# A change to a kernel

A Trainium2 kernel in raw Bass. Each change is traced through the code before it is run; then its result is given, and at the end why.

## The inputs

From the reference program:

~~~python
D_MODEL = 1024
BATCH = 1
SEQ = 512
DEPTH = 2
N_MIXERS = 2
SSM_GROUP = 16
SSM_GROUPS = D_MODEL // SSM_GROUP
SSM_STATE = 64
DT_MIN = 1e-3
DT_MAX = 1e-1
SSM_C_STD = 0.5
SB_HEADS = 16
SB_HEAD_DIM = D_MODEL // SB_HEADS
Q_BLOCK = 128
FFN_HIDDEN = -(-8 * D_MODEL // (3 * 256)) * 256
DEEPNORM_ALPHA = (2 * DEPTH) ** 0.25
DEEPNORM_BETA = (8 * DEPTH) ** -0.25
LN_EPS = 1e-5
N_SSM_LAYERS = (DEPTH + 1) // 2
N_SB_LAYERS = DEPTH // 2
A_GROUPS = 8
A_GROUP_DIM = 64
A_WIDTH = A_GROUPS * A_GROUP_DIM
A_CHUNK = 128
B_HEADS = 8
B_HEAD_DIM = 64
B_WIDTH = B_HEADS * B_HEAD_DIM
B_BRANCHES = ((128, 1), (512, 4), (2048, 16))
B_BLOCK = 128
C_HEADS = 4
C_DK = 128
C_DV = 256
C_GATE_RANK = 16
C_TAU = 16.0
C_CHUNK = 64
D_FF = 2816
CONV_W = 3
EPS = 1e-6
NEG = -1e30
N_EVEN = (DEPTH + 1) // 2
N_ODD = DEPTH // 2
EVEN_IN = 2 * A_WIDTH + 3 * B_WIDTH
ODD_IN = 2 * C_HEADS * C_DK + 2 * C_HEADS * C_DV + C_GATE_RANK
_drawn_inputs = setup_inputs
def setup_inputs(seed=0):
    out = dict(first_inputs(seed))
    for name, value in second_inputs(seed + 1).items():
        if name != "x":
            out[name + "_2"] = value
    return out
def setup_inputs(seed=0):
    import zlib
    import numpy as np
    out = dict(_drawn_inputs(seed))
    spreads = {}
    factors = {'ssm_a_re': 8.0,
     'ev_a_ln_g_2': 3.069,
     'ev_a_ln_b_2': 8.0,
     'ev_q_g_2': 8.0,
     'ev_k_g_2': 8.0,
     'ffn_conv_b_2': 6.837}
    for name, (base, spread) in spreads.items():
        noise = np.random.default_rng([zlib.crc32(name.encode()), seed]).standard_normal(out[name].shape)
        drawn = base * np.exp(spread * noise) if base else spread * noise
        out[name] = __import__('jax').numpy.asarray(drawn.astype(out[name].dtype))
    for name, factor in factors.items():
        out[name] = (out[name] * factor).astype(out[name].dtype)
    return out
~~~

## The kernel

This version passes the check below. Parts that the changes do not touch are left out, as marked.

~~~python
import math
from contextlib import ExitStack
import concourse.bass as bass
from concourse import mybir
ALU = mybir.AluOpType
ACT = mybir.ActivationFunctionType
AX = mybir.AxisListType
F32 = mybir.dt.float32
F32R = mybir.dt.float32r
I32 = mybir.dt.int32
P = 128
SEQ = 512
D = 1024
DC = D // P
# ... lines 15 to 17 left out
DEPTH = 2
ALPHA = (2 * DEPTH) ** 0.25
LN_EPS = 1e-5
RMS_EPS = 1e-6
GROUPS, GH, GP = 64, 16, 64
PAIRS = GROUPS // 2
TAU = 8
NCH = SEQ // TAU
LAGS = TAU + 1
# ... lines 27 to 39 left out
KB = 1024
# ... lines 41 to 69 left out
def build_blocks(nc, t, out):
    ST = plan_stages()
    run = list(ST)
    with ExitStack() as ctx:
# ... lines 74 to 78 left out
        def at(name, shape, offset, dtype=F32):
            return nc.alloc_sbuf_tensor_at(name, shape, dtype, offset=offset)
        def new(name, shape, dtype=F32):
# ... lines 82 to 84 left out
            here = top[0]
# ... lines 86 to 91 left out
        bank = [psum[:, i, :] for i in range(8)]
# ... lines 93 to 95 left out
        xhi, xhi_at = new("x_hi", [P, DC, SEQ], F32R)
        xlo, _ = new("x_lo", [P, DC, SEQ], F32R)
        res, res_at = new("residual", [P, DC, SEQ])
        hhi, hid_at = new("hidden_hi", [P, FC, SEQ], F32R)
        hlo, _ = new("hidden_lo", [P, FC, SEQ], F32R)
        tmp_a, tmp_at = new("tmp_a", [P, 2, SEQ])
# ... lines 102 to 111 left out
        marks, _ = new("marks", [P, 16])
# ... lines 113 to 126 left out
        d_bc, _ = new("d_rows", [P, 512])
        prm_st = at("param_rows", [NROW, P], wst_at + 12 * KB)
        conv_st = at("conv_rows", [CROW, 2, P], wst_at + 12 * KB + 512)
        small_st = at("small_rows", [SROW, P], wst_at + 12 * KB + 1536)
# ... lines 131 to 142 stand in the diff
        states = at("states", [P, NCH + 1, 2, PAIRS], whi_at)
        seg_pow = at("segment_powers", [P, 2, SEGS, 2, PAIRS], hid_at + 68 * KB)
        s_tmp = at("state_tmp", [P, SEGS * (SEGS - 1) // 2 * 2 * PAIRS], tmp_at)
        a_st = at("a_stage", [PAIRS, 3, 2 * GP], whi_at + 24 * KB)
        dt_st = at("dt_stage", [PAIRS, 2], whi_at + 26 * KB - 512)
        sp_ = at("ssm_scalars", [P, 24, PAIRS], whi_at + 26 * KB)
        lam = at("lam_powers", [P, 2, LAGS, PAIRS], whi_at + 29 * KB)
        ki = at("exp_bits", [P, PAIRS], whi_at + 29 * KB + 2304 + 256, I32)
        ll = at("lam_step", [P, 2, 2, PAIRS], whi_at + 17 * KB + 512)
        lam_neg = at("lam_powers_neg", [P, 2, LAGS, PAIRS], whi_at + 20 * KB)
        lam_rev = at("lam_powers_down", [P, 2, TAU, PAIRS], whi_at + 18 * KB)
        bt = at("b_cols", [P, 2, GH, PAIRS], wst_at)
        ct = at("c_cols", [P, 2, PAIRS, GH], wst_at + 4 * KB)
        bb = at("b_bar", [P, 2, 2 * GH, PAIRS], wst_at + 8 * KB)
        l_tmp = at("lam_tmp", [P, 2, GH, PAIRS], tmp_at)
        y_gelu = at("y_gelu", [P, 4, SEQ], tmp_at)
        x_perm = at("x_by_group", [P, 32, TAU, GH], hid_at)
# ... lines 160 to 165 left out
        drop = at("drop", [P, 2, STICK], tmp_at)
        keep = at("keep", [P, 2, STICK], hid_at + 76 * KB)
        lnp = at("ln_part", [P, STICK], tmp_at + 10 * KB)
        drop_sum = at("drop_sums", [P, 3 * P], hid_at + 86 * KB)
        after, _ = new("mask_after", [P, P])
# ... lines 171 to 226 left out
        part_done, evac_done = sem("part_done"), sem("evac_done")
# ... lines 228 to 236 left out
        w_ready, pool_link, k_done, k_copied, toe_zero, toe_ready, toe_last = (
            sem(n) for n in "w_ready pool_link k_done k_copied toe_zero toe_ready toe_last".split())
        s_in, s_copied, tr_x, xhi_done, xd_ready, scan_done = (
            sem(n) for n in "s_in s_copied tr_x xhi_done xd_ready scan_done".split())
        y_done, y_copied, tr_y, gelu_done = (sem(n) for n in "y_done y_copied tr_y gelu_done".split())
        x_ready, x_permuted = sem("x_ready"), sem("x_permuted")
# ... lines 243 to 270 left out
        def linker(eng, s):
            count = [0]
            def link(ins):
                count[0] += 1
                ins.then_inc(s, 1)
                eng.wait_ge(s, count[0])
# ... lines 277 to 286 left out
        def tile_source(name, i, half, first=0):
# ... lines 288 to 307 left out
        def tile_view(w, name, half):
            if "down" in name:
                return w[:, half, 0:DOWN_K * P].rearrange("p (k n) -> p k n", k=DOWN_K)
            return w[:, half, :].rearrange("p (k n) -> p k n", k=DC)
# ... lines 312 to 319 stand in the diff
            sp.dma_start(a_st[:, 1, :], t["ssm_a_im"][0].rearrange("(j g) p -> j (g p)", g=2)).then_inc(ld_a, 16)
            sp.dma_start(dt_st[:, :], t["ssm_log_dt"][0].rearrange("(j g) -> j g", g=2)).then_inc(ld_a, 16)
            for ri, name in enumerate(("ssm_b_re", "ssm_b_im")):
                sp.dma_start(b_st[:, ri, :], t[name][0].rearrange("(j g) p h -> j (g p h)", g=2)).then_inc(ld_b, 16)
            xv = t["x"][0].rearrange("(c s) (hf f) -> hf c s f", s=TAU, hf=2)
            for hf in range(2):
                sp.dma_start(xnat[hf * 64:hf * 64 + 64, :, :], xv[hf]).then_inc(ld_x, 16)
            for ri, name in enumerate(("ssm_c_re", "ssm_c_im")):
# ... lines 328 to 330 left out
            for hf in range(2):
                sp.dma_start(d_bc[hf * 64:hf * 64 + 64, :],
                             t["ssm_d"][:, hf * 512:hf * 512 + 512].to_broadcast([64, 512])).then_inc(ld_d, 16)
# ... lines 334 to 347 left out
            sp.wait_ge(w_ready, 8)
            sp.wait_ge(prm_copied, 1)
            sp.wait_ge(k_done, 4)
            sp.wait_ge(k_copied, 4)
            sp.wait_ge(toe_zero, 1)
# ... lines 353 to 370 left out
        def _(pool):
# ... lines 372 to 377 left out
                                    pattern=[[1, P]], channel_multiplier=-1).then_inc(consts, 1)
            link(nc.gpsimd.memset(up_to[:, :], 1.0))
            nc.gpsimd.affine_select(out=up_to[:, :], in_=up_to[:, :], compare_op=ALU.is_ge, fill=0.0, base=0,
                                    pattern=[[-1, P]], channel_multiplier=1).then_inc(consts, 1)
# ... lines 382 to 388 stand in the diff
            shape = [P, 4, LAGS, GH]
            def still():
                nc.gpsimd.tensor_tensor(pool_pad[:, :], one_col[:, :], one_col[:, :], ALU.mult)
            with pool.Fori(0, PAIRS // 4) as i:
                js = bass.ds(i * 4, 4)
                l4, neg4 = ([x[:, ri, :, js].rearrange("p k j -> p j k").unsqueeze(3).to_broadcast(shape) for ri in range(2)]
                            for x in (lam, lam_neg))
                c4 = [ct[:, ri, js, :].unsqueeze(2).to_broadcast(shape) for ri in range(2)]
# ... lines 397 to 408 left out
                nc.gpsimd.tensor_tensor(wi, wi, w_tmp[:, :, :, :], ALU.add).then_inc(w_ready, 1)
                pool.wait_ge(w_ready, i + 1)
            pool.wait_ge(toe_zero, 1)
            pool.wait_ge(k_copied, 4)
            for s in range(TOE_POOL, TAU):
# ... lines 414 to 424 left out
            def deviation_sums(n):
                pool.wait_ge(evac_done, chunk_done(n, 1))
                sum_link(nc.gpsimd.tensor_tensor(acc, res[:, 0, :], res[:, 1, :], ALU.add))
                pool.wait_ge(shift_done, n + 1)
                for c in range(1, DC - 1):
                    if c < 4:
                        pool.wait_ge(ln_shifted, n * DC + c + 1)
                    else:
                        pool.wait_ge(evac_done, chunk_done(n, c))
# ... lines 434 to 441 left out
            def square_sums(n):
                for c in range(DC - 1):
                    pool.wait_ge(evac_done, chunk_done(n, c))
# ... lines 445 to 452 left out
            pool.wait_ge(evac_done, ST["k"].evac1)
# ... lines 454 to 461 left out
            pool.wait_ge(evac_done, ST["v"].evac1)
# ... lines 463 to 479 left out
            pool.wait_ge(x_ready, 5 * DC)
# ... lines 481 to 496 left out
            pool.wait_ge(evac_done, ST["ev_vb"].evac1)
# ... lines 498 to 502 left out
            for c in range(4):
                nc.gpsimd.tensor_copy(xhi[:, c, :], u_f[:, c, :]).then_inc(gm_hi, 1)
                pool.wait_ge(gm_hi, c + 1)
                nc.gpsimd.tensor_tensor(xlo[:, c, :], u_f[:, c, :], xhi[:, c, :].bitcast(F32), ALU.subtract).then_inc(gm_ready, 1)
# ... lines 507 to 509 left out
            pool.wait_ge(x_ready, 7 * DC)
# ... lines 511 to 518 left out
            nc.gpsimd.tensor_tensor(wga_lo[:, :, :], wga[:, :, :], wga_hi[:, :, :].bitcast(F32), ALU.subtract).then_inc(wga_ready, 1)
            square_sums(7)
        @block.tensor
        def _(pe):
# ... lines 523 to 549 left out
            for b in range(8):
# ... lines 551 to 556 left out
                for n in range(8):
                    g = b * 8 + n
                    hf = g // 32
                    rows = x_perm[hf * 64:hf * 64 + 64, g % 32, :, :].rearrange("p s h -> p (s h)")
                    mm = nc.tensor.transpose(bank[b][:, n * NCH:(n + 1) * NCH], rows,
                                             ident[hf * 64:hf * 64 + 64, hf * 64:hf * 64 + 64])
                mm.then_inc(tr_u, 1)
            def x_features(f, b):
                hf = f // 4
                for s in range(TAU):
                    mm = nc.tensor.transpose(bank[b][:, s * NCH:(s + 1) * NCH],
                                             xnat[hf * 64:hf * 64 + 64, s, (f % 4) * P:(f % 4 + 1) * P],
                                             ident[hf * 64:hf * 64 + 64, hf * 64:hf * 64 + 64])
# ... lines 570 to 582 left out
            def state_inputs(n):
# ... lines 584 to 586 left out
                for jj in range(4):
                    for ri in range(2):
                        for half in range(2):
                            mm = nc.tensor.matmul(bank[4 + n % 2][half * 64:half * 64 + 64, (jj * 2 + ri) * NCH:(jj * 2 + ri + 1) * NCH],
# ... lines 591 to 637 stand in the diff
                wh, wl = tile_view(whi, name, half), tile_view(wlo, name, half)
                for k in range(kn):
                    hi, lo = wh[:, k, col:col + P], wl[:, k, col:col + P]
                    nc.tensor.matmul(dst, hi, xh[:, k0 + k, :], start=(start and k == 0), stop=False)
                    nc.tensor.matmul(dst, hi, xl[:, k0 + k, :], start=False, stop=False)
                    mm = nc.tensor.matmul(dst, lo, xh[:, k0 + k, :], start=False, stop=(stop and k == kn - 1))
                return mm
            def feature_stage(name, xh, xl, ready, shift_of=None):
                st = ST[name]
                def bank_free(i, b):
                    if st.evacs == 2:
                        pe.wait_ge(evac_done, i * 2 + (st.evac0 + b % 2 - 1))
                    else:
                        pe.wait_ge(evac_done, i * 4 + (st.evac0 + b - 3))
                pe.wait_ge(evac_done, st.evac0)
# ... lines 653 to 677 left out
            def down_stage(name, shift_of=None):
                st = ST[name]
                pe.wait_ge(evac_done, st.evac0)
                def units2(i):
                    for u in range(2):
                        pe.wait_ge(evac_done, i * 2 + (st.evac0 + u - 1))
# ... lines 684 to 704 left out
            def norm(n):
# ... lines 706 to 714 left out
                pe.wait_ge(evac_done, chunk_done(n, DC - 1))
                nc.tensor.matmul(bank[5], ones_mean[:, :], res[:, DC - 1, :], start=False, stop=True).then_inc(ln_sums, 1)
# ... lines 717 to 719 left out
            def token_stage(name, xh, xl):
                st = ST[name]
                pe.wait_ge(evac_done, st.evac0)
                with pe.Fori(0, st.iters) as i:
                    for half in range(2):
                        pe.wait_ge(wlo_done, i * 2 + (st.it0 * 2 + half + 1))
                        wh, wl = tile_view(whi, name, half), tile_view(wlo, name, half)
                        for n in range(TT):
                            pe.wait_ge(evac_done, i * 8 + (st.evac0 + 4 * half + n - 7))
                            dst = bank[4 * half + n][:, 0:256]
# ... lines 730 to 735 left out
            def stick_attention():
                pe.wait_ge(evac_done, ST["v"].evac1 - 4)
# ... lines 738 to 755 left out
                def sums(hd, h):
# ... lines 757 to 760 left out
                    for c0, c1 in ((0, 512), (512, 1024), (1024, 1280)):
                        mm = nc.tensor.matmul(flat[:, c0:c1], up_to[:, :], sp[:, c0:c1], start=True, stop=(c0 == 0),
                                              skip_group_check=True)
# ... lines 764 to 769 left out
                    for to, c0, c1 in ((REST[1] + P, 2 * P, 3 * P), (REST[0] + P, 0, 2 * P)):
                        mm = nc.tensor.matmul(flat[:, to:to + c1 - c0], ones[:, :], drop_sum[:, c0:c1], start=False, stop=True,
                                              skip_group_check=True)
                    mm.then_inc(cs_done, 1)
                def mix(hd, h, pair):
# ... lines 775 to 778 left out
                    dst = bank[7][half:half + 64, :]
# ... lines 780 to 801 left out
            def even_tables():
                pe.wait_ge(evac_done, ST["ev_v"].evac1)
# ... lines 804 to 811 left out
            def gated_mlp():
                pe.wait_ge(ws_ready, 8)
                pe.wait_ge(vn_ready, TT)
                for c in range(4):
                    if c == 3:
                        pe.wait_ge(evac_done, ST["ev_qk"].evac1)
                    for gi in range(2):
                        g = 2 * c + gi
                        dst = gm_bank[c][gi * 64:gi * 64 + 64, :]
# ... lines 821 to 832 left out
            def dilated_attention():
                pe.wait_ge(gm_copied, 4)
                pe.wait_ge(tables, 1)
                pe.wait_ge(evac_done, ST["ev_vb"].evac1)
# ... lines 837 to 886 left out
            def linear_attention():
                pe.wait_ge(evac_done, ST["od_r"].evac1)
# ... lines 889 to 914 left out
                def outputs(h):
# ... lines 916 to 918 left out
                    for dv in range(2):
                        dst = bank[4 + 2 * (h % 2) + dv]
# ... lines 921 to 944 left out
            for name in run:
# ... lines 946 to 990 left out
                elif name in ("cdown0", "cdown1"):
# ... lines 992 to 994 left out
                    else:
                        pe.wait_ge(evac_done, ST[name].evac1)
# ... lines 997 to 1008 left out
                elif name == "od_v":
                    pe.wait_ge(la_lin, GLA_HEADS)
                    token_stage(name, xhi, xlo)
                elif name == "od_r":
                    feature_stage(name, xhi, xlo, lambda k: (x_ready, 6 * DC + k + 1))
                    linear_attention()
                elif name == "od_out":
                    feature_stage(name, xhi, xlo, lambda k: (go_ready, k + 1))
                    norm(7)
        @block.scalar
        def _(act):
            act.wait_ge(tr_c, 4)
            for ri in range(2):
                for n in range(8):
                    src = bank[3 + 2 * ri + n // 4][:, (n % 4) * P:(n % 4 + 1) * P].rearrange(
                        "p (j g h) -> p j g h", g=2, h=GH)
                    for gi in range(2):
                        half = slice(gi * 64, gi * 64 + 64)
                        ins = nc.scalar.copy(ct[half, ri, n * 4:(n + 1) * 4, :], src[half, :, gi, :])
                    ins.then_inc(c_copied, 1)
            act.wait_ge(tr_prm, 1)
            nc.scalar.copy(prm[:, :], bank[7][:, 0:small0 + SROW]).then_inc(prm_copied, 1)
            act.wait_ge(trig_in, 1)
            nc.scalar.activation(sp_[:, 8, :], sp_[:, 6, :], ACT.Sin).then_inc(trig_out, 1)
            nc.scalar.activation(sp_[:, 9, :], sp_[:, 7, :], ACT.Sin).then_inc(trig_out, 1)
            for b in range(8):
                act.wait_ge(tr_u, b + 1)
                nc.scalar.copy(uu[:, b * 8:(b + 1) * 8, :],
# ... lines 1037 to 1043 stand in the diff
            def copy_states(n):
                act.wait_ge(s_in, n + 1)
                src = bank[4 + n % 2][:, :].rearrange("p (j r c) -> p r c j", j=4, r=2)
                dst = states[:, 1:NCH + 1, :, n * 4:(n + 1) * 4].rearrange("p c r j -> p r c j")
                nc.scalar.copy(dst, src).then_inc(s_copied, 1)
            for n in range(8):
                if n >= 2:
                    act.wait_ge(s_in, n - 1)
                for ri in range(2):
                    act.wait_ge(tr_v, 2 * n + ri + 4)
                    nc.scalar.copy(vt[n % 2][:, ri, :, :],
                                   bank[2 * (n % 2) + ri][:, :].rearrange("p (j n) -> p j n", j=4)).then_inc(vt_copied, 1)
                if n > 0:
                    copy_states(n - 1)
# ... lines 1058 to 1067 stand in the diff
                if n >= 4:
                    act.wait_ge(hid_ready, n - 3)
                nc.scalar.activation(y_gelu[:, n % 4, :].rearrange("p (c s) -> p s c", s=TAU),
                                     bank[n][:, :].rearrange("p (s c) -> p s c", s=TAU),
                                     ACT.Gelu_apprx_tanh).then_inc(gelu_done, 1)
            def split(it, half, wait_parts):
                act.wait_ge(w_landed[half], it * 16 + 16)
                if wait_parts is not None:
                    act.wait_ge(part_done, wait_parts)
                nc.scalar.copy(whi[:, half, :], wst[:, half, :]).then_inc(whi_done, 1)
# ... lines 1078 to 1089 left out
            def gate_stage(name, func):
                st = ST[name]
                def body(i, split_next):
                    split_next(0)
                    for u in range(2):
                        act.wait_ge(part_done, i * 4 + (st.part0 + u + 1))
                        act.wait_ge(evac_done, i * 2 + (st.evac0 + u - 1))
# ... lines 1097 to 1111 left out
            def layer_norm(n, affine):
                act.wait_ge(ln_sums, 2 * n + 1)
                nc.scalar.activation(mean_sq, bank[5], ACT.Square).then_inc(ln_m2, 1)
                nc.scalar.copy(mean, bank[5]).then_inc(ln_m2, 1)
# ... lines 1116 to 1119 left out
                for c in range(DC + 1):
                    if c < DC:
                        act.wait_ge(ln_n, n * DC + c + 1)
                        g, b = (prm[:, col + c:col + c + 1] for col in affine)
                        if n < 3:
                            nc.scalar.activation(xhi[:, c, :], res[:, c, :], ACT.Identity, bias=b, scale=g).then_inc(ln_hi, 1)
                        nc.scalar.activation(res[:, c, :], res[:, c, :], ACT.Identity, bias=b, scale=g).then_inc(ln_a, 1)
                    if n == 3 and c > 0:
# ... lines 1128 to 1130 left out
                        nc.scalar.activation(sq[:, (c - 1) % 2, :], res[:, c - 1, :], ACT.Square).then_inc(ln_sq, 1)
            def rms_norm(n):
                if n > 4:
                    m = sq_count(n)
                    act.wait_ge(evac_done, chunk_done(n, DC - 1))
                    act.wait_ge(ln_sq_used, m)
                    nc.scalar.activation(sq[:, 0, :], res[:, DC - 1, :], ACT.Square).then_inc(ln_sq, 1)
# ... lines 1138 to 1141 left out
                for c in range(DC):
                    act.wait_ge(rms_t, (n - 4) * DC + c + 1)
                    nc.scalar.copy(xhi[:, c, :], tmp_c[:, c % 2, :]).then_inc(ln_hi, 1)
# ... lines 1145 to 1147 left out
            def stick_attention():
# ... lines 1149 to 1152 left out
                def soft(hd, h, first=False):
# ... lines 1154 to 1162 left out
                    nc.scalar.copy(keep[:, hd % 2, :], z).then_inc(z_copied, 1)
# ... lines 1164 to 1178 left out
            def feature_stage(name, func, dst):
                st = ST[name]
                def body(i, split_next):
                    for half in range(2):
                        for u in range(2):
                            n = 2 * half + u
                            act.wait_ge(part_done, i * 4 + (st.part0 + n + 1))
                            nc.scalar.activation(dst[:, bass.ds(i * 4 + n, 1), :], bank[n].unsqueeze(1), func).then_inc(evac_done, 1)
                        split_next(half)
                stage_loop(name, body)
            def token_stage(name, func, dst):
                st = ST[name]
                def body(i, split_next):
                    for half in range(2):
                        for n in range(TT):
                            act.wait_ge(part_done, i * 8 + (st.part0 + 4 * half + n + 1))
                            nc.scalar.activation(dst[:, n, bass.ds(i * 512 + half * 256, 256)], bank[4 * half + n][:, 0:256],
                                                 func).then_inc(evac_done, 1)
                        split_next(half)
                stage_loop(name, body)
            def conv_stage(name):
                st = ST[name]
                layer = int(name[-1])
                def body(i, split_next):
                    split_next(0)
                    for u in range(2):
                        act.wait_ge(part_done, i * 4 + (st.part0 + u + 1))
                        act.wait_ge(evac_done, i * 2 + (st.evac0 + u - 1))
# ... lines 1207 to 1213 left out
            def even_tables():
                for n in range(2):
                    act.wait_ge(ws_tr, n + 1)
                    nc.scalar.copy(ws_t[:, 4 * n:4 * n + 4, :], bank[5 + n].rearrange("p (g s) -> p g s", g=4)).then_inc(ws_copied, 1)
# ... lines 1218 to 1221 left out
            def head_norms():
                act.wait_ge(evac_done, ST["ev_qk"].evac1)
# ... lines 1224 to 1233 left out
            def dilated_attention():
# ... lines 1235 to 1245 left out
                def copy_turned(h):
                    act.wait_ge(tr_p, h + 1)
                    act.wait_ge(pv_done, h + 1)
                    nc.scalar.copy(prob_t[:, :], psum[:, 4:7, :].rearrange("p b n -> p (b n)")[:, 0:STICK]).then_inc(pt_copied, 1)
# ... lines 1250 to 1278 left out
            def linear_attention():
# ... lines 1280 to 1290 left out
                for h in range(GLA_HEADS):
                    for dv in range(2):
                        m = 2 * h + dv
                        act.wait_ge(go_done, m + 1)
                        nc.scalar.copy(go[:, m, :], bank[4 + m % 4]).then_inc(go_copied, 1)
# ... lines 1296 to 1307 left out
            act.wait_ge(y_done, 8)
# ... lines 1309 to 1313 left out
            for name in run:
# ... lines 1315 to 1355 left out
                elif name == "od_q":
                    split_stage(name)
                    act.wait_ge(ga_done, 1)
                    nc.scalar.copy(ga_t[:, :], bank[4]).then_inc(ga_copied, 1)
# ... lines 1360 to 1375 left out
                elif name in ("cdown0", "cdown1"):
# ... lines 1377 to 1380 left out
                    else:
                        split_stage(name)
                        for n in range(2 * TT):
# ... lines 1384 to 1386 left out
                            nc.scalar.copy(out_t[:, n // 2, 512:1024], bank[n]).then_inc(go_link, 1)
# ... lines 1388 to 1397 left out
        def _(dve):
# ... lines 1399 to 1411 left out
            V.memset(marks[:, 0:1], 0.0).then_inc(evac_done, 4)
            for n, primed in enumerate((lw_done, o_ready, vt_copied, pt_copied, b_ready, pv_done, o_done, tr_v, sc_done, z_copied)):
                V.memset(marks[:, n + 1:n + 2], 0.0).then_inc(primed, 3 if primed is tr_v else 1)
# ... lines 1415 to 1418 left out
            V.tensor_copy(a_st[:, 2, :].rearrange("j (g p) -> j g p", g=2),
                          dt_st[:, :].unsqueeze(2).to_broadcast([PAIRS, 2, GP])).then_inc(a_rows, 1)
            dve.wait_ge(ld_x, 32)
            V.tensor_copy(x_perm[:, :, :, :], xnat[:, :, :].rearrange("p s (g h) -> p g s h", h=GH)).then_inc(x_permuted, 1)
# ... lines 1423 to 1457 left out
            for ri in range(2):
                V.tensor_copy(bt[:, ri, :, :], bank[1 + ri][:, :].rearrange("p (h j) -> p h j", h=GH)).then_inc(b_copied, 1)
# ... lines 1460 to 1464 left out
            def cmul(o, a, b, tmp):
# ... lines 1466 to 1469 left out
                tt(o[0], o[0], tmp[0], ALU.subtract)
# ... lines 1471 to 1477 left out
            for k in range(TAU):
                V.tensor_copy(lam_rev[:, :, k, :], lam[:, :, TAU - 1 - k, :])
            V.tensor_copy(ll[:, 0, :, :], lam[:, 0, TAU:TAU + 1, :].to_broadcast([P, 2, PAIRS]))
            V.tensor_copy(ll[:, 1, 0, :], lam[:, 1, TAU, :])
            V.tensor_scalar(lam_neg[:, :, :, :], lam[:, :, :, :], -1.0, 0.0, ALU.mult, ALU.add)
            V.tensor_scalar(ll[:, 1, 1, :], lam[:, 1, TAU, :], -1.0, 0.0, ALU.mult, ALU.add).then_inc(lam_ready, 1)
# ... lines 1484 to 1494 left out
            tt(s(14), s(14), s(15), ALU.subtract)
            tt(s(17), s(14), s(12), ALU.mult)
            cmul([bb[:, ri, 0:GH, :] for ri in range(2)], [bt[:, ri, :, :] for ri in range(2)],
# ... lines 1498 to 1509 stand in the diff
                    n = i * 2 + buf
                    js = bass.ds(i * 8 + buf * 4, 4)
                    lv = [lam_rev[:, ri, :, js].rearrange("p k j -> p j k").unsqueeze(3).to_broadcast(shape)
                          for ri in range(2)]
                    bv = [bb[:, ri, 0:GH, js].rearrange("p h j -> p j h").unsqueeze(2).to_broadcast(shape) for ri in range(2)]
                    o = [v_buf[:, buf, ri, :, :].rearrange("p j (k h) -> p j k h", k=TAU) for ri in range(2)]
# ... lines 1516 to 1521 left out
                    V.tensor_tensor(o[0], o[0], v_tmp[:, 0], ALU.subtract)
# ... lines 1523 to 1535 left out
            scan(V.memset(states[:, 0, :, :], 0.0))
# ... lines 1537 to 1557 left out
            V.memset(marks[:, 11:12], 0.0).then_inc(scan_done, 1)
            dve.wait_ge(xd_ready, 1)
            def put_gelu(n):
# ... lines 1561 to 1564 left out
                V.tensor_tensor(hlo[:, f, :], y_gelu[:, n % 4, :], hhi[:, f, :].bitcast(F32), ALU.subtract).then_inc(hid_ready, 1)
            for b in range(8):
                dve.wait_ge(y_done, b + 1)
                y = xnat[:, :, (b // 2) * P:(b // 2 + 1) * P].rearrange("p s (g h) -> p g s h", g=8)[:, b % 2::2, :, :]
                V.tensor_tensor(y, bank[b][:, :].rearrange("p (g s h) -> p g s h", g=4, s=TAU), y, ALU.add).then_inc(y_copied, 1)
            def split(it, half):
                dve.wait_ge(whi_done, it * 2 + half + 1)
                V.tensor_tensor(wlo[:, half, :], wst[:, half, :], whi[:, half, :].bitcast(F32),
                                ALU.subtract).then_inc(wlo_done, 1)
# ... lines 1574 to 1588 left out
            def put_hidden(src, m, count):
                V.tensor_copy(hhi[:, bass.ds(m, 1), :], src).then_inc(zhi_done, 1)
                dve.wait_ge(zhi_done, count)
                V.tensor_tensor(hlo[:, bass.ds(m, 1), :], src, hhi[:, bass.ds(m, 1), :].bitcast(F32),
                                ALU.subtract).then_inc(hid_ready, 1)
            def gate_stage(name, m0):
                st = ST[name]
                def body(i, split_next):
                    split_next(0)
                    for u in range(2):
                        dve.wait_ge(part_done, i * 4 + (st.part0 + u + 3))
                        dve.wait_ge(act_out, i * 2 + (st.pair0 - DC + u + 1))
                        V.tensor_tensor(tmp_b[:, u, :], bank[2 + u][:, :], tmp_a[:, u, :], ALU.mult).then_inc(evac_done, 1)
                        dve.wait_ge(evac_done, i * 2 + (st.evac0 + u + 1))
                        put_hidden(tmp_b[:, u:u + 1, :], i * 2 + (m0 + u), i * 2 + (st.pair0 + u + 1))
                    split_next(1)
# ... lines 1605 to 1611 stand in the diff
            def square(n, c):
                if c < 4:
                    dve.wait_ge(ln_shifted, n * DC + c + 1)
                else:
                    dve.wait_ge(evac_done, chunk_done(n, c))
                if c == DC - 1:
                    dve.wait_ge(acc_link, acc_count(n - 1) + 3)
                V.tensor_tensor(dev_slot[c], res[:, c, :], res[:, c, :], ALU.mult).then_inc(dev_sq, 1)
            def shift(n):
                dve.wait_ge(shift_done, n + 1)
                dve.wait_ge(evac_done, chunk_done(n, 3))
                for c in range(DC):
                    V.scalar_tensor_tensor(res[:, c, :], bank[4], -1.0 / (2 * P * (1.0 if c < 4 else ALPHA)), res[:, c, :],
                                           ALU.mult, ALU.add).then_inc(ln_shifted, 1)
                    if 1 <= c <= 4:
# ... lines 1627 to 1633 stand in the diff
                    dve.wait_ge(part_done, st.part0 + c + 1)
                    if n < 4 and c >= 4:
                        dve.wait_ge(ln_shifted, n * DC + c + 1)
                    residual(bank[c % 4], c, n)
# ... lines 1638 to 1643 left out
            def down_stage(name, n=None):
# ... lines 1645 to 1655 left out
                looped = st.iters // 2 if n is not None and n < 4 else st.iters - 2
# ... lines 1657 to 1659 left out
                if n is not None and n < 4:
# ... lines 1661 to 1670 left out
            def pass_split(n):
                dve.wait_ge(acc_link, acc_count(n))
                V.memset(marks[:, 15:16], 0.0).then_inc(wlo_done, 1)
            def norm(n):
                dve.wait_ge(ln_m2, 2 * n + 1)
                dve.wait_ge(ln_sums, 2 * n + 2)
                V.tensor_tensor(variance, bank[6], mean_sq, ALU.subtract).then_inc(ln_var, 1)
                dve.wait_ge(ln_m2, 2 * n + 2)
                def centre(c):
                    V.tensor_tensor(res[:, c, :], res[:, c, :], mean, ALU.subtract).then_inc(ln_xc, 1)
# ... lines 1681 to 1683 left out
                for c in range(DC + 2):
                    if c < DC:
# ... lines 1686 to 1689 left out
                        V.tensor_tensor(res[:, c, :], res[:, c, :], rstd_ln, ALU.mult).then_inc(ln_n, 1)
# ... lines 1691 to 1694 left out
                    if n < 3 and c >= 2:
                        m = c - 2
                        dve.wait_ge(ln_a, n * DC + m + 1)
                        V.tensor_tensor(xlo[:, m, :], res[:, m, :], xhi[:, m, :].bitcast(F32), ALU.subtract).then_inc(x_ready, 1)
            def copy_stage(name, dst, scale):
                st = ST[name]
                def body(i, split_next):
                    for half in range(2):
                        for u in range(2):
                            n = 2 * half + u
                            dve.wait_ge(part_done, i * 4 + (st.part0 + n + 1))
                            V.tensor_scalar(dst[:, bass.ds(i * 4 + n, 1), :], bank[n].unsqueeze(1), scale, 0.0,
                                            ALU.mult, ALU.add).then_inc(evac_done, 1)
                        split_next(half)
                stage_loop(name, body)
            def token_stage(name, dst, hold=False):
                st = ST[name]
                def body(i, split_next):
                    for half in range(2):
                        for n in range(TT):
                            dve.wait_ge(part_done, i * 8 + (st.part0 + 4 * half + n + 1))
                            V.tensor_copy(dst[:, n, bass.ds(i * 512 + half * 256, 256)],
                                          bank[4 * half + n][:, 0:256]).then_inc(evac_done, 1)
# ... lines 1718 to 1720 left out
            def stick_attention():
# ... lines 1722 to 1734 left out
                def log_weights(hd, h):
                    for part in range(2):
                        dve.wait_ge(cs_done, h * 2 + (part + 1))
                        w = keep[:, hd % 2, STICK_PARTS[part]]
                        V.tensor_tensor(w, w, cs[:, STICK_PARTS[part]], ALU.subtract).then_inc(lw_done, 1)
                def put_pair(p):
                    dve.wait_ge(o_done, p * 2 + 3)
                    V.tensor_copy(hhi[:, bass.ds(p, 1), :], bank[7].unsqueeze(1)).then_inc(o_hi, 1)
                    dve.wait_ge(o_hi, p + 1)
                    V.tensor_tensor(hlo[:, bass.ds(p, 1), :], bank[7].unsqueeze(1), hhi[:, bass.ds(p, 1), :].bitcast(F32),
                                    ALU.subtract).then_inc(o_ready, 1)
# ... lines 1746 to 1756 left out
            def rms(n, gcol):
                dve.wait_ge(act_link, 2 * n + 2)
                first = (n - 4) * DC
                for c in range(DC + 1):
                    if 2 <= c < DC:
                        dve.wait_ge(x_ready, n * DC + c - 1)
# ... lines 1763 to 1767 left out
                    if c >= 1:
                        m = c - 1
                        dve.wait_ge(ln_hi, 3 * DC + first + m + 1)
                        V.tensor_tensor(xlo[:, m, :], tmp_c[:, m % 2, :], xhi[:, m, :].bitcast(F32), ALU.subtract).then_inc(x_ready, 1)
# ... lines 1772 to 1776 left out
            def conv_stage(name):
# ... lines 1778 to 1780 left out
                def body(i, split_next):
# ... lines 1782 to 1789 left out
                    for u in range(2):
                        dve.wait_ge(part_done, i * 4 + (st.part0 + u + 3))
                        dve.wait_ge(act_out, i * 2 + (st.pair0 - DC + u + 1))
                        V.tensor_tensor(tmp_b[:, u, :], bank[2 + u], tmp_a[:, u, :], ALU.mult).then_inc(evac_done, 1)
                        dve.wait_ge(evac_done, i * 2 + (st.evac0 + u + 1))
# ... lines 1795 to 1797 left out
            def put_x(src, m, hi_sem, ready, count):
                V.tensor_copy(xhi[:, bass.ds(m, 1), :], src).then_inc(hi_sem, 1)
                dve.wait_ge(hi_sem, count)
                V.tensor_tensor(xlo[:, bass.ds(m, 1), :], src, xhi[:, bass.ds(m, 1), :].bitcast(F32),
                                ALU.subtract).then_inc(ready, 1)
            link = linker(dve, ev_link)
            def gate_norm():
                dve.wait_ge(evac_done, ST["ev_v"].evac1)
# ... lines 1806 to 1808 left out
                V.memset(marks[:, 14:15], 0.0).then_inc(gv_var, 1)
                dve.wait_ge(gv_rstd, 1)
                for n in range(TT):
                    V.tensor_scalar(gv_t[:, n, :], gv_t[:, n, :], gv_mv[:, n, 0:1], gv_rs[:, n:n + 1],
                                    ALU.subtract, ALU.mult).then_inc(gv_scaled, 1)
            def gated_mlp():
# ... lines 1815 to 1819 left out
                for c in range(4):
                    dve.wait_ge(gm_done, c + 1)
                    V.tensor_tensor(mixed[:, c % 2, :].rearrange("p (n t) -> p n t", n=TT),
                                    gm_bank[c].rearrange("p (n t) -> p n t", n=TT),
                                    mix_bias[:, c, :].unsqueeze(1).to_broadcast([P, TT, P]), ALU.add).then_inc(step_link, 1)
# ... lines 1825 to 1907 left out
            def linear_attention():
# ... lines 1909 to 1912 left out
                def states_of(h):
# ... lines 1914 to 1919 left out
                    for n in range(GLA_CHUNKS - 1):
                        hf, m, a = n % 2, n // 4, (n // 2) % 2
# ... lines 1922 to 2030 left out
~~~

## The check

Each version is built for the chip and then run in the instruction-level simulator with its race detector on. The run must end, and the outputs must be finite and agree with the reference within bounds. A version can fail by a data race, a semaphore race, a deadlock, NaN or inf, wrong values, a read of memory that it has not written, or a refusal by the build. The simulator fills memory that was never written with NaN and refuses most reads of bytes that still belong to an earlier tile.

## Change 1, to the kernel above

~~~diff
--- before.py
+++ after.py
@@ -131,12 +131,13 @@
         xnat = at("x_natural", [P, TAU, 512], hid_at + 72 * KB)
         w_re = at("cl_re", [P, PAIRS, LAGS, GH], hid_at)
         w_im = at("cl_im_neg", [P, PAIRS, LAGS, GH], hid_at + 18 * KB)
-        toe = at("toeplitz", [P, GROUPS, P], hid_at + 36 * KB)
+        toe = at("toeplitz", [P, 4, TAU, 16, GH], hid_at + 36 * KB)
         v_tmp = at("v_tmp", [P, 2, 4, TAU, GH], hid_at + 68 * KB)
         uu = at("u_chunks", [P, GROUPS, NCH], res_at)
         vt = [at("bl_rows0", [P, 2, 4, P], wst_at), at("bl_rows1", [P, 2, 4, P], tmp_at + 8 * KB)]
         v_buf = at("bl_piece", [P, 2, 2, 4, TAU * GH], tmp_at)
-        k_rows = at("k_rows", [P, 16, P], tmp_at + 8 * KB)
+        k_rows = at("k_rows", [P, TAU, 16, GH], tmp_at + 8 * KB)
+        x_f = at("x_feat", [P, DC, SEQ], xhi_at)
         w_tmp = at("w_tmp", [P, 4, LAGS, GH], tmp_at + 13 * KB + 512)
         b_st = at("b_stage", [PAIRS, 2, 2 * GP * GH], whi_at)
         c_st = at("c_stage", [P, 2, 8, 2, GP], whi_at + 16 * KB)
@@ -312,8 +313,8 @@
         TOE_POOL = 5 * TAU // 8
         def toeplitz_rows(eng, s, done):
             for q in range(4):
-                eng.dma_start(toe[s * GH:(s + 1) * GH, (q // 2) * 32 + q % 2:(q // 2) * 32 + 32:2, s * GH:P],
-                              k_rows[q * 32:q * 32 + GH, :, 0:P - s * GH]).then_inc(done, 16)
+                eng.dma_start(toe[s * GH:(s + 1) * GH, q, s:TAU, :, :],
+                              k_rows[q * 32:q * 32 + GH, 0:TAU - s, :, :]).then_inc(done, 16)
         @block.sync
         def _(sp):
             sp.dma_start(a_st[:, 0, :], t["ssm_a_re"][0].rearrange("(j g) p -> j (g p)", g=2)).then_inc(ld_a, 16)
@@ -382,7 +383,7 @@
             pool.wait_ge(mask_ones, 1)
             nc.gpsimd.affine_select(out=chunk_mask[:, :], in_=chunk_mask[:, :], compare_op=ALU.is_ge, fill=0.0, base=0,
                                     pattern=[[1, P]], channel_multiplier=-1).then_inc(consts, 1)
-            nc.gpsimd.memset(toe[:, :, :], 0.0).then_inc(toe_zero, 1)
+            nc.gpsimd.memset(toe[:, :, :, :, :], 0.0).then_inc(toe_zero, 1)
             pool.wait_ge(c_copied, 16)
             pool.wait_ge(lam_ready, 1)
             pool.wait_ge(tr_u, 8)
@@ -591,47 +592,57 @@
                                                   vt[n % 2][:, ri, jj, half * 64:half * 64 + 64], uu[:, 2 * (4 * n + jj) + half, :],
                                                   start=True, stop=True)
                 mm.then_inc(s_in, 1)
+            pe.wait_ge(xhi_done, DC)
             for n in range(8):
                 v_rows(n)
                 if n > 0:
                     state_inputs(n - 1)
             state_inputs(7)
             pe.wait_ge(s_copied, 8)
-            for b in range(4):
-                pe.wait_ge(w_ready, 4 + b + 1)
-                for q in range(4):
+            for b0 in (0, 2):
+                pe.wait_ge(w_ready, 4 + b0 + 2)
+                for swap in range(2):
                     for s in range(4):
-                        g = (q // 2) * 32 + 2 * (b * 4 + s) + q % 2
-                        j, half = g // 2, (g % 2) * 64
                         for ri, w in enumerate((w_re, w_im)):
-                            mm = nc.tensor.matmul(bank[4 + b][q * 32:q * 32 + 32, s * P:(s + 1) * P],
-                                                  bb[half:half + 64, ri, :, j], w[half:half + 64, j, 0:TAU, :], start=(ri == 0), stop=(ri == 1))
-                mm.then_inc(k_done, 1)
-            def y_parts(b):
-                for hf in range(2):
-                    for s in range(4):
-                        yield hf * 32 + (b // 2) * 8 + 2 * s + b % 2, bank[b][hf * 64:hf * 64 + 64, s * P:(s + 1) * P]
+                            for q in range(4):
+                                b = b0 + ((q % 2) ^ swap)
+                                g = (q // 2) * 32 + 2 * (b * 4 + s) + q % 2
+                                j, half = g // 2, (g % 2) * 64
+                                mm = nc.tensor.matmul(bank[4 + b][q * 32:q * 32 + 32, s * P:(s + 1) * P],
+                                                      bb[half:half + 64, ri, :, j], w[half:half + 64, j, 0:TAU, :],
+                                                      start=(ri == 0), stop=(ri == 1))
+                mm.then_inc(k_done, 2)
+            def y_part(b, s, hf):
+                return hf * 32 + (b // 2) * 8 + 2 * s + b % 2, bank[b][hf * 64:hf * 64 + 64, s * P:(s + 1) * P]
+            def toe_of(g):
+                return toe[:, g // 32 * 2 + g % 2, :, g % 32 // 2, :]
             pe.wait_ge(s_copied, 8)
             pe.wait_ge(k_copied, 4)
             pe.wait_ge(toe_ready, TOE_POOL * 4 * 16)
             pe.wait_ge(toe_last, (TAU - TOE_POOL) * 4 * 16)
             for b in range(8):
-                for n, (g, dst) in enumerate(y_parts(b)):
-                    nc.tensor.matmul(dst, uu[:, g, :], toe[:, g, :], start=(n % 4 == 0), stop=False, skip_group_check=True)
+                for s in range(4):
+                    for hf in range(2):
+                        g, dst = y_part(b, s, hf)
+                        nc.tensor.matmul(dst.rearrange("p (t h) -> p t h", h=GH), uu[:, g, :], toe_of(g), start=(s == 0),
+                                         stop=False, skip_group_check=True)
             def y_features(n):
                 pe.wait_ge(y_copied, n // 2 * 2 + 2)
                 x_features((n % 2) * 4 + n // 2, n).then_inc(tr_y, 1)
             pe.wait_ge(scan_done, 1)
-            for b in range(8):
-                for g, dst in y_parts(b):
-                    j, half = g // 2, (g % 2) * 64
+            for b0 in range(0, 8, 2):
+                for s in range(4):
                     for ri, w in enumerate((w_re, w_im)):
-                        mm = nc.tensor.matmul(dst, states[half:half + 64, 0:NCH, ri, j], w[half:half + 64, j, 1:LAGS, :],
-                                              start=False, stop=(ri == 1), skip_group_check=True)
-                mm.then_inc(y_done, 1)
-                if b >= 3 and b % 2 == 1:
-                    y_features(b - 3)
-                    y_features(b - 2)
+                        for b in (b0, b0 + 1):
+                            for hf in range(2):
+                                g, dst = y_part(b, s, hf)
+                                j, half = g // 2, (g % 2) * 64
+                                mm = nc.tensor.matmul(dst, states[half:half + 64, 0:NCH, ri, j], w[half:half + 64, j, 1:LAGS, :],
+                                                      start=False, stop=(ri == 1), skip_group_check=True)
+                mm.then_inc(y_done, 2)
+                if b0 >= 2:
+                    y_features(b0 - 2)
+                    y_features(b0 - 1)
             y_features(6)
             y_features(7)
             def products(dst, name, half, col, kn, xh, xl, k0, start, stop):
@@ -1037,7 +1048,7 @@
                                bank[b][:, :].rearrange("p (g c) -> p g c", g=8)).then_inc(u_copied, 1)
             def x_high(f):
                 act.wait_ge(tr_x, f + 1)
-                nc.scalar.copy(xhi[:, f, :].rearrange("p (c s) -> p s c", s=TAU),
+                nc.scalar.copy(x_f[:, f, :].rearrange("p (c s) -> p s c", s=TAU),
                                bank[f][:, :].rearrange("p (s c) -> p s c", s=TAU)).then_inc(xhi_done, 1)
             for f in range(DC):
                 x_high(f)
@@ -1058,10 +1069,10 @@
             copy_states(7)
             for b in range(4):
                 act.wait_ge(k_done, b + 1)
-                if b == 2:
+                if b == 0:
                     act.wait_ge(w_ready, 8)
-                nc.scalar.copy(k_rows[:, b * 4:(b + 1) * 4, :],
-                               bank[4 + b][:, :].rearrange("p (g n) -> p g n", g=4)).then_inc(k_copied, 1)
+                nc.scalar.copy(k_rows[:, :, b * 4:(b + 1) * 4, :],
+                               bank[4 + b][:, :].rearrange("p (g t h) -> p t g h", g=4, t=TAU)).then_inc(k_copied, 1)
             nc.scalar.preload_act_table(ACT.Gelu_apprx_tanh)
             def gelu(n):
                 act.wait_ge(tr_y, n + 1)
@@ -1498,12 +1509,7 @@
                  [s(16 + ri).unsqueeze(1).to_broadcast([P, GH, PAIRS]) for ri in range(2)],
                  [l_tmp[:, ri, :, :] for ri in range(2)])
             link(V.tensor_copy(bb[:, :, GH:2 * GH, :], bb[:, :, 0:GH, :]))
-            for f in range(DC):
-                dve.wait_ge(xhi_done, f + 1)
-                V.tensor_tensor(xlo[:, f, :].rearrange("p (c s) -> p s c", s=TAU),
-                                bank[f][:, :].rearrange("p (s c) -> p s c", s=TAU),
-                                xhi[:, f, :].bitcast(F32).rearrange("p (c s) -> p s c", s=TAU),
-                                ALU.subtract).then_inc(x_ready, 1)
+            V.memset(marks[:, 11:12], 0.0).then_inc(x_ready, DC)
             shape = [P, 4, TAU, GH]
             with dve.Fori(0, 4) as i:
                 for buf in range(2):
@@ -1605,7 +1611,9 @@
                 stage_loop(name, body)
             def residual(bank_, m, n):
                 here = res[:, bass.ds(m, 1), :]
-                if n is None or n > 4:
+                if n == 0:
+                    V.scalar_tensor_tensor(here, x_f[:, m:m + 1, :], ALPHA, bank_.unsqueeze(1), ALU.mult, ALU.add).then_inc(evac_done, 1)
+                elif n is None or n > 4:
                     V.tensor_tensor(here, here, bank_.unsqueeze(1), ALU.add).then_inc(evac_done, 1)
                 else:
                     V.scalar_tensor_tensor(here, here, ALPHA, bank_.unsqueeze(1), ALU.mult, ALU.add).then_inc(evac_done, 1)
@@ -1627,7 +1635,7 @@
                         square(n, c - 1)
             def out_stage(name, n):
                 st = ST[name]
-                if n < 4:
+                if 0 < n < 4:
                     for c in range(DC):
                         link(V.tensor_tensor(res[:, c, :], xhi[:, c, :].bitcast(F32), xlo[:, c, :].bitcast(F32), ALU.add))
                 for c in range(DC):
~~~

### Trace

1. Hunks in order.
 - Layout: `toe` becomes [P,4,TAU,16,GH], `k_rows` becomes [P,TAU,16,GH], and `x_f` (F32) is laid over `xhi`.
 - `toeplitz_rows`: new destination and source slices.
 - Pool: the memset of `toe` takes five dimensions.
 - PE: a wait on `xhi_done`, K matmuls in bank pairs with `k_done` +2, `toe_of`, reordered Y loops with `y_done` +2.
 - ACT: `x_high` writes `x_f`, the `w_ready` wait moves to b == 0, and the `k_rows` copy is permuted.
 - DVE: the `xlo` loop is replaced by a memset raising `x_ready` by DC.
 - `residual`: a case n == 0 reads `x_f`; `out_stage` skips the `xhi + xlo` sum for n == 0.

2. Sizes. `toe` was 64*128*4 = 32 KB and is now 4*8*16*16*4 = 32 KB. `k_rows` was 16*128*4 = 8 KB and is now 8*16*16*4 = 8 KB. `x_f` is 8*512*4 = 16 KB, exactly `xhi`. No range grows.

3. Does the K layout agree from end to end? K writes g = (q//2)*32 + 2*(b*4+s) + q%2 at partitions q*32 of bank 4+b, columns s*128, in (lag, h) order. ACT splits the columns as (g t h), permutes to t g h, and stores at `k_rows[:, t, b*4+s, h]`. The DMA for row block s sends `k_rows[q*32:q*32+GH, 0:TAU-s]` to `toe[s*GH:(s+1)*GH, q, s:TAU]`.
 - Shapes are [16, 8-s, 16, 16] on both sides: s=0 gives 8 lags, s=4 gives 4, s=7 gives 1.
 - Output time t receives lag t-s.
 - `toe_of(g)` takes q = g//32*2 + g%2 and index g%32//2. For g=0: q 0, index 0. For g=35: q 3, index 1; the writer with q=3, b=0, s=1 gives 32+2+1 = 35. For g=63: q 3, index 15.
 The layouts match. Each DMA puts its partitions in dim 0, and its free part is one contiguous run.

4. Are the new operands legal? The moving operand `toe_of(g)` is [128, 8, 16] with steps 256 and 1; `dst.rearrange` gives [64, 8, 16], 128 columns inside one bank. The ACT copy is [P, 8, 4, 16] on both sides, fp32. The memset has four free dimensions, fully contiguous. The Trainium skill (SBUF page) describes a 4-D layout of step/count pairs with the channel count carried separately, so four free pairs fit.

5. Does the scattered `k_rows` copy hit live bytes? It covers tmp_at+8 KB to +16 KB from b=0 onward. `w_tmp` sits at +13.5 KB with 2304 bytes, and Pool uses it until the last `w_ready`. The wait `act.wait_ge(w_ready, 8)` now stands at b == 0, before the first such copy. `vt[1]` covers +8 to +12 KB; its last PE readers precede the K matmuls, and `copy_states(7)` waits `s_in`. Can the earlier wait deadlock? The printed Pool code before `w_ready` waits on other engines for `mask_ones`, `c_copied`, `lam_ready` and `tr_u`, all upstream of K; lines 397 to 408 are left out.

6. K order. For b0=0, swap=0: q=0,2 (rows 0-63) write bank 4, and q=1,3 (rows 64-127) write bank 5. With swap=1 they exchange. Every (bank, q) pair gets s=0..3 once. Does a start destroy an open sum? For q=0: s=0 ri=0 starts, ri=1 adds, then s=1 starts. The matmuls between go to other quadrants or the other bank. By the PSUM page of the Trainium skill, a start clears the bits of the bank in the written quadrants only, so q=2's start in bank 4 leaves q=0's bits alone. Two groups are now open in one bank, in separate quadrants. How the group check treats that is not printed, and these matmuls have no `skip_group_check`.

7. Row tiles. At the turn from swap 0 to swap 1, q=3 wrote bank b0+1 quadrant 3 from rows 64-127, then q=0 writes its quadrant 0 from rows 0-63. The measured collision needs the same bank and quadrant. Each quadrant q always receives row tile q%2, so two row tiles never meet in one.

8. Inputs and counts of K. Bank b needs pairs j = b*4+s and 16+b*4+s, meaning Pool trips b and 4+b, so w_ready 5+b. For b0+1 that is 6+b0, the value waited for. `k_done` goes 2, then 4. ACT's waits 1,2 pass at 2 and 3,4 pass at 4; SP waits 4. The skill states that matmuls complete in program order, so the increment on the last covers both banks. While ACT reads banks 4 and 5, PE writes 6 and 7. PE enters Y only after `k_copied` 4.

9. Y, first pass. Formerly n%4==0 picked s=0 of each hf; now `start=(s == 0)` does. The hf halves are separate quadrant pairs. Columns s=1..3 find clear bits and overwrite.
 Second pass: b even uses state rows 0-63, b odd 64-127, and each goes to its own bank. All matmuls add. `y_done` becomes 2, 4, 6, 8; DVE waits b+1. At b0=2 `y_features(0)` and (1) wait `y_copied` 2, at b0=6 features 4 and 5 wait 6, and 6 and 7 follow after the loop. DVE needs only `y_done` already raised, so there is no cycle.

10. Banks after x features. DVE no longer reads them; ACT is the only reader. `pe.wait_ge(xhi_done, DC)` stands before `v_rows(0)` and `state_inputs`, so all eight copies have landed before PE rewrites any bank. Old waits inside `v_rows` are left out, but an `x_ready` of 8 arrives before DVE enters the v loop.

11. Does removing DVE's `xhi_done` waits expose another buffer? DVE can start the v loop sooner. `v_buf` takes tmp_at+0 to 8 KB, earlier used by `l_tmp`, which is DVE's own. `v_tmp` takes hid_at+68 to 72 KB, below `xnat` and above `toe`, which ends at 68. `vt[0]` over `bt` is written only after PE's `tr_v`, which needs `v_buf`, later than the `bb` arithmetic. No printed reader is uncovered.

12. The memset on marks column 11 raises `x_ready` by 8, the sum the loop gave, so later thresholds such as `5 * DC` keep their meaning. Column 11 is written again for `scan_done`; both are writes on the VectorE in-order queue with the v loop and its PE waits between, and no one reads the column.

13. Who writes `x_f` before the n == 0 residual reads it? ACT wrote all eight chunks. DVE's `part_done` wait comes from PE, which had waited `xhi_done` 8, so the order is transitive. The operand is fp32 in SBUF and the bank is the only PSUM input. The result is x*ALPHA + bank, with x now exact instead of hi+lo. Here m is the Python integer c. A looped down stage with n=0 would slice by register, but `out_stage` carries this case as printed.

14. `res` for n == 0 is first written by the residual, over `uu`. PE's last `uu` reads are in the first Y pass, long before `part_done` of this stage. The readers of `res` wait for `evac_done` or `ln_shifted`. The next write to the `xhi` bytes is ACT's norm(0), after `ln_n`, which needs all residuals. `xlo` is first written in norm(0). A layer-0 reader of `xhi` or `xlo` in the left-out lines cannot be seen; the printed layer-0 path feeds from `hhi` and `hlo`.

15. Weighing. No printed line yields a fault. The riskiest new access is the DVE read of `x_f` without its own `xhi_done` wait; `pe.wait_ge(xhi_done, DC)` together with `dve.wait_ge(part_done, st.part0 + c + 1)` closes it. What remains open is the group check's view of two open groups in different quadrants of one bank, and left-out readers of `xlo`. The forecast is a pass.

Verdict before the run: it passes the check (chance of passing: 80 in 100).

### Result

The version read memory that it had not written, or went out of bounds.

~~~text
RuntimeError: Attempt to read data for sbuf tensor residual_54 (id: 12) accessed memory that's potentially conflicting with
  - u_chunks_79 (line 80, 
~~~

## Trying a fix

The message, cut after "(line 80, ", reports a read of `residual_54` whose bytes still belong to `u_chunks_79`, which is laid at `res_at`. `shift(n)` waits only for `chunk_done(n, 3)`, then reads and rewrites `res[:, c, :]` for all eight chunks. The divisor `ALPHA` for c >= 4 shows that those chunks are shifted before their residual, and `out_stage` waits `ln_shifted` ahead of it. Formerly the `xhi + xlo` sum filled `res` first; `if 0 < n < 4` removed that fill, so chunks 4 to 7 are read unwritten. The case n == 0 of `residual` would also overwrite their shift. A repair must feed the shift from `x_f` for these chunks and let their residual read the shifted `res`. Restoring the sum would undo the saving.

~~~diff
--- before.py
+++ after.py
@@ -1612,5 +1612,5 @@
             def residual(bank_, m, n):
                 here = res[:, bass.ds(m, 1), :]
-                if n == 0:
+                if n == 0 and m < 4:
                     V.scalar_tensor_tensor(here, x_f[:, m:m + 1, :], ALPHA, bank_.unsqueeze(1), ALU.mult, ALU.add).then_inc(evac_done, 1)
                 elif n is None or n > 4:
@@ -1630,5 +1630,6 @@
                 dve.wait_ge(evac_done, chunk_done(n, 3))
                 for c in range(DC):
-                    V.scalar_tensor_tensor(res[:, c, :], bank[4], -1.0 / (2 * P * (1.0 if c < 4 else ALPHA)), res[:, c, :],
+                    src = x_f[:, c, :] if n == 0 and c >= 4 else res[:, c, :]
+                    V.scalar_tensor_tensor(res[:, c, :], bank[4], -1.0 / (2 * P * (1.0 if c < 4 else ALPHA)), src,
                                            ALU.mult, ALU.add).then_inc(ln_shifted, 1)
                     if 1 <= c <= 4:
~~~

Chunks 0 to 3 are first written by the residual and chunks 4 to 7 by the shift, both from `x_f`, before any printed read of `res`. The shift's term still cancels its ALPHA in the later residual. No count or buffer changes; the earlier `part_done` waits order the `x_f` reads, and norm 0 overwrites `xhi` only after `ln_n`. Left-out readers and a hidden later fault remain the risk, so a pass is likely. Chance of passing: 88 in 100.

The patched version passed the check.

The pass confirms that the shift's unfilled read was the fault. It does not test the two hunks apart, and the patched version was not run on a chip. The patch cures the fault, gives up nothing of the change and adds no wait. One wording in the cause is false: "waits only for `chunk_done(n, 3)`". `shift` first waits with `dve.wait_ge(shift_done, n + 1)`. The word "must" in that cause is also too strong: copying chunks 4 to 7 of `x_f` into `res` in `out_stage`, ahead of `shift`, would fill them too, at the price of added copies, while their residual would still have to read the shifted `res`.

## Why change 1 failed

An operation that updates a buffer in place needs the buffer filled first, and its result must be the input of the next step. That rule follows from the code: `shift` reads what it rewrites. Before the change, the sum in `out_stage` filled all eight chunks ahead of both.

A chip would be harmed, by the code: the junk is overwritten, but chunks 0 to 3 are shifted and 4 to 7 are not, so the layer norm mixes two offsets. The size of that error was not measured.

The trace in hindsight. Step 14 failed: "`res` for n == 0 is first written by the residual" and "The readers of `res` wait for `evac_done` or `ln_shifted`". The first holds only for chunks 0 to 3. The second was stated without going through the readers chunk by chunk: `shift` does wait for `evac_done`, but only up to `chunk_done(n, 3)`, while its loop runs to `DC`. The lines `if n < 4 and c >= 4:` and `dve.wait_ge(ln_shifted, n * DC + c + 1)` put the later residuals after it. The call of `shift` is in left-out lines, but these waits, its loop and its operands are printed.

Step 13 checked that `x_f` was written and accepted x*ALPHA + bank for every chunk, although for m >= 4 the replaced branch took in the shifted value. Step 15's "No printed line yields a fault" falls with them. The layout recount in step 3, the bank recount in step 6 and the `k_done` counts in step 8 hold.

To carry over. When a change drops the fill of a buffer and redirects one reader to the source, list every other operation that reads or updates the buffer in place between the fill and that reader, chunk by chunk, and check that its update still reaches the result.
